# A change to a kernel

A Trainium2 kernel in raw Bass. Each change is traced through the code before it is run; then its result is given, and at the end why.

## The inputs

From the reference program:

~~~python
D_MODEL = 1024
BATCH = 1
SEQ = 512
DEPTH = 1
CTX_LEN = 256
GRID_W = 64
EPS = 1e-6
N_ATTN_HEADS = 8
ATTN_DH = 64
ATTN_DV = 2 * ATTN_DH
ATTN_QK_DIM = N_ATTN_HEADS * 2 * ATTN_DH
ATTN_V_DIM = N_ATTN_HEADS * ATTN_DV
ATTN_SCALE = ATTN_DH ** -0.5
ATTN_QBLOCK = 128
ROPE_THETA = 10000.0
ROPE_AXIS_DIM = ATTN_DH // 2
D_SSD = D_MODEL
SSD_HEADDIM = 64
SSD_HEADS = D_SSD // SSD_HEADDIM
SSD_GROUPS = 4
SSD_HPG = SSD_HEADS // SSD_GROUPS
SSD_STATE = 128
SSD_CONV_W = 3
SSD_CHUNK = 64
XBC_DIM = D_SSD + 2 * SSD_GROUPS * SSD_STATE
IN_SPLITS = (ATTN_QK_DIM, 2 * ATTN_QK_DIM, 2 * ATTN_QK_DIM + ATTN_V_DIM, 2 * ATTN_QK_DIM + ATTN_V_DIM + D_SSD, 2 * ATTN_QK_DIM + ATTN_V_DIM + D_SSD + XBC_DIM, 2 * ATTN_QK_DIM + ATTN_V_DIM + D_SSD + XBC_DIM + 2 * SSD_HEADS)
IN_COLS = IN_SPLITS[-1] + 2 * D_MODEL
N_EXPERTS = 64
EXPERT_FF = 256
SHARED_FF = 256
TOP_K = 8
N_EXPERT_GROUPS = 8
TOPK_GROUPS = 4
ROUTED_SCALE = 2.5
MOE_BLOCK = 128
DEPTH_2 = 2
N_MIXERS = 2
def setup_inputs(seed=0):
    out = dict(first_inputs(seed))
    for name, value in second_inputs(seed + 1).items():
        if name != "x":
            out[name + "_2"] = value
    return out
def setup_inputs(seed=0):
    import zlib
    import numpy as np
    out = dict(_drawn_inputs(seed))
    spreads = {}
    factors = {'lam_k2': 2.834,
     'd_skip': 2.707,
     'attn_norm_2': 2.748,
     'ffn_norm_2': 2.686,
     'a_q_norm_2': 8.0,
     'a_k_norm_2': 8.0,
     'b_gate_bias_f_2': 4.282,
     'b_gate_bias_b_2': 3.745,
     'b_out_norm_2': 6.084}
    for name, (base, spread) in spreads.items():
        noise = np.random.default_rng([zlib.crc32(name.encode()), seed]).standard_normal(out[name].shape)
        drawn = base * np.exp(spread * noise) if base else spread * noise
        out[name] = jnp.asarray(drawn.astype(out[name].dtype))
    for name, factor in factors.items():
        out[name] = (out[name] * factor).astype(out[name].dtype)
    return out
~~~

## The kernel

This version passes the check below. Parts that the changes do not touch are left out, as marked.

~~~python
from collections import Counter
from contextlib import ExitStack
import concourse.bass as bass
from concourse import mybir
from concourse.alu_op_type import AluOpType as ALU
ACT = mybir.ActivationFunctionType
AX = mybir.AxisListType
F32 = mybir.dt.float32
F32R = mybir.dt.float32r
BF16 = mybir.dt.bfloat16
I32 = mybir.dt.int32
U32 = mybir.dt.uint32
P = 128
D = 1024
KT = D // P
T = 512
TC = 256
TA = T + TC
TT = T // P
AT = TA // P
# ... lines 21 to 23 left out
E_N, E_F = 64, 256
# ... lines 25 to 40 left out
CH_DIL = CH_SH + 3
CH_DILO = CH_DIL + 36
# ... lines 43 to 51 left out
SPLIT = [c for first, n in RUNS.items() for c in range(first, first + n)]
LO_APART = (CH_FF0, CH_FF1)
VEC = {}
def _cols():
    at = 0
    for name, n in [("cc", 16), ("b_ada", 48), ("g_pre_mix", 8), ("g_post_mix", 8), ("g_pre_ffn", 8),
# ... lines 58 to 60 left out
        VEC[name] = (at, n)
        at += n
    return at
NVEC = _cols()
CONSTS = ["ident", "ones", "pair", "triu", "tril", "triu_strict", "gtriu", "gtril"]
# ... lines 66 to 75 left out
    "sh_silu", "rt_experts", "rt_turned", "rt_hot", "rt_listed", "rt_rows",
    "dt_act_link", "context_rebuilt", "dve_link", "wdt_hi", "wdt_lo", "dt_rows", "dt_rows_out", "dt_exps", "xbc_rebuilt", "ssd_skip", "ssd_cxw", "ssd_cstatemm", "ssd_cstate",
    "st_sq", "st_acc", "st_sums", "st_ln", "st_rs", "st_normed", "st_full_v", "st_full_s", "ada_gain",
# ... lines 79 to 85 stand in the diff
    "gla_zeroed", "lg_ln", "lg_out", "lg_rstd", "lg_silu", "lg_sq", "lg_sums", "lin_abs", "lin_evac",
    "lin_exp", "lin_gate", "lin_ln", "lin_raw", "lin_z", "lin_zt",
    "ff0_gated", "ff0_prod", "ff1_gated", "ff1_prod", "fn_sq", "fn_acc", "fn_hi", "fn_lo", "fn_ss", "fn_ln", "fn_rs",
# ... lines 89 to 95 left out
def two_blocks(nc, wstream, x_t, ctx_t, vecs, consts, rope_t, gmask_t, dmask_t, iota_t, w_dt, w_router,
               we_gu, we_down, w_z, w_gate_fb, h2, ys, x_saved, out_t, dbg, stop):
    ctx = ExitStack()
    with ctx:
        def sb(name, shape, dt=F32):
            return ctx.enter_context(nc.sbuf_tensor(name, shape, dt))
        made = {}
        def sem(name):
            if name in MOE_SEMS:
                name = BLOCK1_SEMS[6 + MOE_SEMS.index(name)]
            if name in BLOCK2_SEMS:
                name = BLOCK1_SEMS[BLOCK2_SEMS.index(name)]
            if name not in made:
                made[name] = ctx.enter_context(nc.semaphore(name))
            return made[name]
# ... lines 111 to 130 left out
        ps = ctx.enter_context(nc.psum_tensor("ps", [P, 8, 512], F32))
        pf = ps[:, :, :].rearrange("p b n -> p (b n)")
        def bank(b, n=512, off=0):
            return pf[:, b * 512 + off:b * 512 + off + n]
        def view(at, *dims):
            n = 1
            for d in dims:
                n *= d
            ap = arena[:, at:at + n]
            if len(dims) == 2:
                return ap.rearrange("p (a b) -> p a b", b=dims[1])
            if len(dims) == 3:
                return ap.rearrange("p (a b c) -> p a b c", b=dims[1], c=dims[2])
            return ap
# ... lines 145 to 149 left out
        def split(ap, *dims):
            if len(dims) == 2:
                return ap.rearrange("p (a b) -> p a b", b=dims[1])
            return ap.rearrange("p (a b c) -> p a b c", b=dims[1], c=dims[2])
        def v(name, a=0, n=None):
            at, m = VEC[name]
            return vec[:, at + a:at + a + (m if n is None else n)]
        C = {name: cst[:, i, :] for i, name in enumerate(CONSTS)}
        XT = view(0, KT, T)
        HT = view(4096, KT, T)
        R = 8192
# ... lines 161 to 184 left out
        def whalf(c, part):
            first = run_of(c)
# ... lines 187 to 189 left out
        def chunk_hi(act, c):
            arrived(act, c)
            if c - 2 >= run_of(c):
                act.wait_ge(sem("chunk_done"), c - 1)
            act.activation(whalf(c, 0), ring[:, c % NSLOT, :], ACT.Copy).then_inc(sem("chunk_hi"), 1)
        def chunk_lo(pool, c):
            pool.wait_ge(sem("chunk_hi"), SPLIT.index(c) + 1)
# ... lines 197 to 200 left out
        def product(pe, out, c, at, rhs, start, stop, n=P):
# ... lines 202 to 211 left out
        class Halved:
# ... lines 213 to 217 left out
            def high(self, act, i):
                act.activation(self.hi[i], self.src[i], ACT.Copy).then_inc(sem(self.name + "_hi"), 1)
# ... lines 220 to 247 left out
        def ada_scalar(act):
            act.wait_ge(sem("loaded"), 32)
            act.activation(cs[:, :, :], split(v("cc"), KT, 2), ACT.Silu).then_inc(sem("ada_silu"), 1)
            load_exp_ln(act)
            act.wait_ge(sem("lam_dots"), 1)
            act.activation(small[:, 2:4], small[:, 0:2], ACT.Exp).then_inc(sem("lam_exp"), 1)
# ... lines 254 to 260 left out
            act.activation(ADA_OUT[:, 0:D], ADA_ROWS[:, 0:D], ACT.Copy).then_inc(sem("ada_rows"), 1)
            for x, n, m in TOKENS:
                act.wait_ge(sem("st_sums"), m + 1)
                act.activation(RSTD[m], bank(6 + m, n), ACT.Ln, scale=1.0 / D, bias=epst[:, :]).then_inc(sem("st_ln"), 1)
                act.wait_ge(sem("st_ln"), m + 1)
                act.activation(RSTD[m], RSTD[m], ACT.Exp, scale=-0.5).then_inc(sem("st_rs"), 1)
            act.wait_ge(sem("chunk_done"), CH_ADA + 8)
            act.activation(ADA_OUT[:, D:2 * D], ADA_ROWS[:, D:2 * D], ACT.Copy).then_inc(sem("ada_rows"), 1)
            chunk_hi(act, CH_QKV)
        def ada_tensor(pe):
            def turn(half):
                pe.wait_ge(sem("ada_rows"), half + 1)
                for m in range(8 * half, 8 * half + 8):
                    mm = pe.matmul(bank(5, 2, 2 * m), ADA_OUT[:, m * P:m * P + P], C["ident"][0:2, 0:2],
                                   start=True, stop=True)
                return mm
            pe.wait_ge(sem("ada_silu"), 1)
            for n in range(8):
# ... lines 279 to 286 left out
                if n == 6:
                    for x, w, m in TOKENS:
                        pe.wait_ge(sem("st_acc"), 7 * m + 7)
                        pe.matmul(bank(6 + m, w), C["ones"], SQ_TOTAL[m], start=True, stop=True).then_inc(sem("st_sums"), 1)
            turn(1).then_inc(sem("mod_columns"), 1)
# ... lines 292 to 295 left out
            dve.tensor_tensor(fold[:, :], C["ident"][:, 0:E_N], C["ident"][:, E_N:P], ALU.add)
# ... lines 297 to 325 left out
                              ALU.add).then_inc(sem("mod_used"), 1)
            dve.wait_ge(sem("mod_used"), 16 * MOD_GROUPS + 1)
# ... lines 328 to 422 left out
        def swap_halves(sp, dst, src, done):
            for to in range(0, P, 32):
                at = to + 32 if to % 64 == 0 else to - 32
# ... lines 426 to 549 left out
        SC = small[:, 8:40]
        def da_tensor(pe):
            def scores(n, c):
                h, qt = divmod(n, TT)
                if n >= 1:
                    pe.wait_ge(sem("da_exp"), 2 * (n - 1) + c + 1)
                q = Q[64 * c:64 * c + 64, h, qt * P:qt * P + P]
                pe.matmul(bank(2 * c), q, K[64 * c:64 * c + 64, h, 0:512], start=True, stop=True)
                pe.matmul(bank(2 * c + 1, 256), q, K[64 * c:64 * c + 64, h, 512:TA], start=True,
                          stop=True).then_inc(sem("da_scores"), 1)
            def turn(n):
                if n >= 1:
                    pe.wait_ge(sem("da_turned"), n)
                pe.wait_ge(sem("da_diff"), n + 1)
                for t in range(AT):
                    mm = pe.transpose(bank(4, P, t * P), prob(n, 0)[:, t * P:t * P + P], C["ident"])
                mm.then_inc(sem("da_turn"), 1)
            def values(h):
                pe.wait_ge(sem("da_turned"), 4 * h + 4)
                if h >= 1:
                    pe.wait_ge(sem("da_head"), h)
                for t in range(AT):
                    mm = pe.matmul(bank(6), V[:, t, h * P:h * P + P], wT(h)[:, t, :], start=(t == 0),
                                   stop=(t == AT - 1))
                mm.then_inc(sem("da_values"), 1)
# ... lines 575 to 603 left out
                dve.reciprocal(s[:, 6:8], s[:, 4:6]).then_inc(sem("da_recip"), 1)
                dve.wait_ge(sem("da_recip"), n + 1)
# ... lines 606 to 628 left out
        def da_scalar(act):
            def turned(n):
                h, qt = divmod(n, TT)
                act.wait_ge(sem("da_turn"), n + 1)
                if h >= 2 and qt == 0:
                    act.wait_ge(sem("da_values"), h - 1)
                if n == TT:
                    act.wait_ge(sem("context_rebuilt"), 1)
                act.activation(wT(h)[:, :, qt * P:qt * P + P], split(bank(4, TA), AT, P),
                               ACT.Copy).then_inc(sem("da_turned"), 1)
# ... lines 639 to 649 left out
            def exponent(n, c):
                s = SC[:, 16 * (n % 2):16 * (n % 2) + 16]
                act.wait_ge(sem("da_bias"), 2 * n + c + 1)
                if n >= 2:
                    act.wait_ge(sem("da_turn"), n - 1)
                act.activation(prob(n, c), pf[:, 1024 * c:1024 * c + TA], ACT.Exp, scale=0.125,
                               bias=s[:, 2 + c:3 + c], accum_out=s[:, 4 + c:5 + c]).then_inc(sem("da_exp"), 1)
# ... lines 657 to 718 left out
        def part(a, j, base, n, lo, hi):
            at = base + j * n
            return a[:, at + lo:at + hi]
        def xbc_scalar(act):
# ... lines 723 to 734 left out
            for ch in range(8):
# ... lines 736 to 738 left out
                for j in range(2):
                    m = 2 * ch + j
                    for first, n, base in SEGS:
                        ins = act.activation(XBC[:, m, first:first + n], part(acc(ch), j, base, n, 0, n), ACT.Identity,
                                             scale=v("conv_w", 16 + m, 1), bias=v("conv_b", m, 1))
# ... lines 744 to 863 left out
        def ssd_tensor(pe):
# ... lines 865 to 876 left out
            def rows(m, q):
# ... lines 878 to 887 left out
            def turn(i, t, with_b):
                tok = slice(t * P, t * P + P)
                for j in range(KT):
                    mm = pe.transpose(bank(0, P, j * P), XBC[:, j, tok], C["ident"])
                mm.then_inc(sem("ssd_xturn"), 1)
                if with_b:
                    for g in range(SSD_G):
                        mm = pe.transpose(bank(2, P, g * P), XBC[:, 8 + g, tok], C["ident"])
                    mm.then_inc(sem("ssd_bturn"), 1)
            def context_state(t, d):
# ... lines 898 to 903 left out
                for g in range(SSD_G):
                    mm = pe.matmul(bank(4 + 2 * d + g // 2, 256, (g % 2) * 256), CBTOK[t][:, g * P:g * P + P],
                                   CXW[d][:, g * 256:g * 256 + 256], start=(t == 0 and g % 2 == 0), stop=(t == 1),
                                   skip_group_check=True)
                mm.then_inc(sem("ssd_cstatemm"), 1)
            def output(m):
                d = STEPS[m][0]
                for h in range(SSD_H):
                    if h % 8 == 0:
                        pe.wait_ge(sem("ssd_decay"), 2 * m + h // 8 + 1)
                        pe.wait_ge(sem("ssd_ce"), 2 * m + h // 8 + 1)
                    o = bank(half_bank(m, 0), P, (h // 2) * P)[64 * (h % 2):64 * (h % 2) + 64, :]
                    pe.matmul(o, XDT[:, 64 * h:64 * h + 64], DM[:, h, :], start=True, stop=False)
                    mm = pe.matmul(o, STATE[d][:, 64 * h:64 * h + 64], EC[:, h, :], start=False, stop=True)
                mm.then_inc(sem("ssd_ymm"), 1)
# ... lines 919 to 1186 left out
                sp.wait_ge(sem("mod_used"), 16 * q)
# ... lines 1188 to 1198 left out
                        dve.tensor_scalar(MOD_SUM[i], w, x, None, ALU.mult).then_inc(sem("mod_used"), 1)
                    else:
                        dve.wait_ge(sem("mod_used"), 16 * q + 2 * k + i - 1)
                        dve.scalar_tensor_tensor(MOD_SUM[i], w, x, MOD_SUM[i], ALU.mult,
                                                 ALU.add).then_inc(sem("mod_used"), 1)
        def mod_group_tensor(pe, q):
            pe.wait_ge(sem("mod_used"), 16 * (q + 1))
# ... lines 1206 to 1323 left out
        BEI = view(K0 + 32, MAXBLK).bitcast(I32)
# ... lines 1325 to 1377 left out
        def rt_tensor(pe):
            for k in range(KT):
                rows = slice(E_N * (k % 2), E_N * (k % 2) + E_N)
# ... lines 1381 to 1410 left out
            pe.matmul(bank(5, MAXBLK)[0:1], BECOL, C["ident"][:, 0:MAXBLK], start=True, stop=True).then_inc(sem("rt_turned"), 1)
# ... lines 1412 to 1517 left out
        def moe_sync(sp):
# ... lines 1519 to 1528 left out
            first = [sp.value_load(BEI[0:1, s:s + 1], min_val=0, max_val=E_N - 1) for s in range(2)]
# ... lines 1530 to 1559 left out
        def moe_tensor(pe):
            def turn(s):
                for k in range(KT):
                    mm = pe.transpose(bank(2 * s, P, k * P), XB[s][:, k * P:k * P + P], C["ident"])
                mm.then_inc(sem(f"moe_turn{s}"), 1)
# ... lines 1565 to 1616 left out
            for s in range(2):
                pe.wait_ge(sem(f"moe_x{s}"), 16)
                turn(s)
                pe.transpose(bank(6 + s, P), C["ident"], C["ident"]).then_inc(sem(f"moe_x_free{s}"), 1)
# ... lines 1621 to 1624 left out
        def moe_scalar(act):
            def high(s, j, loaded):
                act.wait_ge(sem(f"moe_w{s}{j}"), loaded)
                act.activation(expert_hi(s, j), expert_raw(s, j), ACT.Copy).then_inc(sem("moe_gu_hi"), 1)
            def turned(s, n):
                act.wait_ge(sem(f"moe_turn{s}"), n)
                act.activation(XBT[s][0], pf[:, 1024 * s:1024 * s + 1024], ACT.Copy).then_inc(sem(f"moe_xt_hi{s}"), 1)
# ... lines 1632 to 1634 left out
            def pair_of_blocks(i, back):
# ... lines 1636 to 1641 left out
                act.activation(HIDT[0], bank(6, 256), ACT.Copy).then_inc(sem("moe_hidt0"), 1)
# ... lines 1643 to 1647 left out
                act.activation(YO[0], pf[:, 0:1024], ACT.Copy).then_inc(sem("moe_y0"), 1)
                act.activation(small[:, 60:61], epst[:, :], ACT.Copy).then_inc(sem("moe_y_full0"), 1)
# ... lines 1650 to 1661 left out
        def moe_vector(dve):
# ... lines 1663 to 1666 left out
            def turned(s, n):
                dve.wait_ge(sem(f"moe_xt_hi{s}"), n)
                dve.tensor_tensor(XBT[s][1], pf[:, 1024 * s:1024 * s + 1024], XBT[s][0].bitcast(F32),
                                  ALU.subtract).then_inc(sem(f"moe_xt{s}"), 1)
# ... lines 1671 to 1673 left out
            def pair_of_blocks(i, back):
# ... lines 1675 to 1688 left out
                dve.tensor_copy(YO[1], pf[:, 1024:2048]).then_inc(sem("moe_y1"), 1)
# ... lines 1690 to 1741 left out
        def gather_tensor(pe):
# ... lines 1743 to 1748 left out
            for t in range(TT):
                pe.wait_ge(sem("g_used"), 8 * t + 8)
                for j in range(KT):
                    mm = pe.matmul(bank(j, P, t * P), H2TOK[:, t, j * P:j * P + P], C["ident"], start=False,
                                   stop=(t == TT - 1), skip_group_check=True)
            chunk_done(mm)
        def gather_scalar(act):
            act.wait_ge(sem("chunk_done"), CH_SH + 3)
            for j in range(KT):
                act.activation(F[:, j, :], bank(j), ACT.Copy)
# ... lines 1759 to 1761 left out
        OD = view(R, KT, T)
        def dq(hq, g):
            return view(R + 4096 + 9216 * (hq % 2) + 3072 * g, 2, T)
        def dk(hq, g):
            return view(R + 5120 + 9216 * (hq % 2) + 3072 * g, 2, T)
        def dv(hq, g):
            return view(R + 6144 + 9216 * (hq % 2) + 3072 * g, TT, 256)
# ... lines 1769 to 1807 stand in the diff
                sp.wait_ge(sem("dil_qn"), n + 1)
                swap_halves(sp, DSW, DQN, "dil_swapped")
        def dil_tensor(pe):
            def project(h, aside=None):
                hq, g, s, j = dil_half(h)
                c = CH_DIL + h // 2
                before = dil_norm(h - 1) if h else None
                def between(eighth):
                    if eighth == 2 and aside is not None:
                        aside()
                    if eighth == 4 and before is not None:
# ... lines 1819 to 1821 left out
                if h >= 2:
                    pe.wait_ge(sem("dil_evac"), h - 1)
# ... lines 1824 to 1839 left out
                if j == 0:
                    mm.then_inc(sem("dil_half"), 1)
                else:
                    chunk_done(mm)
            def pair_sums(n, h):
                pe.wait_ge(sem("dil_sq_lo"), n + 1)
                if n >= 1:
# ... lines 1847 to 1899 stand in the diff
                before, n = dil_norm(h - 1) if h else None, dil_norm(h)
                if before is not None:
                    rstd(before)
                if j == 0:
                    act.wait_ge(sem("dil_half"), h // 2 + 1)
                else:
                    act.wait_ge(sem("chunk_done"), CH_DIL + h // 2 + 1)
                    if h // 2 + 2 < 36:
                        chunk_hi(act, CH_DIL + h // 2 + 2)
                if n is None:
                    act.activation(dv(hq, g)[:, 2 * j:2 * j + 2, :].rearrange("p a b -> p (a b)"), bank(5 + h % 2),
                                   ACT.Copy).then_inc(sem("dil_evac"), 1)
                else:
                    if n >= 2:
                        act.wait_ge(sem("dil_qn"), n - 1)
                    if n >= 1:
                        act.wait_ge(sem("dil_ss"), n)
                    act.activation(DSQ, bank(5 + h % 2), ACT.Square)
                    act.activation(DSQ_HI, bank(5 + h % 2), ACT.Square).then_inc(sem("dil_sq"), 1)
                    act.activation(DRAWS[n % 2], bank(5 + h % 2), ACT.Copy).then_inc(sem("dil_evac"), 1)
            def rstd(n):
                act.wait_ge(sem("dil_ss"), n + 1)
                if n >= 1:
                    act.wait_ge(sem("dil_qn"), n)
# ... lines 1924 to 1961 stand in the diff
            for h in range(4 * NH):
                n = dil_norm(h)
                if n is not None:
                    pool.wait_ge(sem("dil_qn"), n + 1)
                    if n >= 1:
                        pool.wait_ge(sem("dil_out"), n)
                    pool.tensor_tensor(DCO, DQN, rope[:, 0, :], ALU.mult).then_inc(sem("dil_cos"), 1)
                if h % 2 == 1 and h // 2 + 2 < 36:
                    chunk_lo(pool, CH_DIL + h // 2 + 2)
            pool.wait_ge(sem("chunk_done"), CH_DIL + 36)
# ... lines 1972 to 1978 stand in the diff
                n = dil_norm(h)
                dve.wait_ge(sem("dil_rstd"), n + 1)
                if n >= 1:
                    dve.wait_ge(sem("dil_cos"), n)
                dve.scalar_tensor_tensor(DQN, DRAWS[n % 2], v(("a_q_norm", "a_k_norm")[s], g, 1), DRS,
                                         ALU.mult, ALU.mult).then_inc(sem("dil_qn"), 1)
            def square_low(h):
                n = dil_norm(h)
                dve.wait_ge(sem("dil_sq"), n + 1)
                dve.tensor_tensor(DSQ_LO, DSQ, DSQ_HI.bitcast(F32), ALU.subtract).then_inc(sem("dil_sq_lo"), 1)
            def rotated(h):
                hq, g, s, j = dil_half(h)
                n = dil_norm(h)
                dve.wait_ge(sem("dil_swapped"), 64 * (n + 1))
                dve.tensor_tensor(DSW, DSW, rope[:, 1, :], ALU.mult).then_inc(sem("dil_sin"), 1)
# ... lines 1994 to 2015 stand in the diff
                if h >= 2 and dil_norm(h - 2) is not None:
                    rotated(h - 2)
                if dil_norm(h - 1) is not None:
# ... lines 2019 to 2043 stand in the diff
        RS = view(R + 32256, T)
        ZT, WG = rope[:, 0, :], rope[:, 1, :]
        RCOL = small[:, 40:44]
        class Scaled:
# ... lines 2048 to 2051 left out
            def high(self, act, k):
                self.ready(act, k)
                act.activation(self.halves[0][k], XT[:, k, :], ACT.Identity, scale=self.gain(k)).then_inc(sem("fn_hi"), 1)
            def square(self, act, k):
                if k >= 2:
                    act.wait_ge(sem("fn_acc"), 7 * self.m + max(1, k - 2))
                elif self.m:
# ... lines 2059 to 2075 left out
            def sums(self, pe, at):
                pe.wait_ge(sem("fn_acc"), 7 * self.m + 7)
                pe.matmul(at, C["ones"], SQ_SUM, start=True, stop=True).then_inc(sem("fn_ss"), 1)
            def rstd(self, act, at):
                act.wait_ge(sem("fn_ss"), self.m + 1)
                act.activation(RS, at, ACT.Ln, scale=1.0 / D, bias=epst[:, :]).then_inc(sem("fn_ln"), 1)
                act.wait_ge(sem("fn_ln"), self.m + 1)
                act.activation(RS, RS, ACT.Exp, scale=-0.5).then_inc(sem("fn_rs"), 1)
            def scale_ready(self, eng):
                eng.wait_ge(sem("fn_rs"), self.m + 1)
        def project_out(name, base, at, hi_at):
# ... lines 2087 to 2101 left out
            def source_high(act, k):
                act.activation(hi[k], src[:, k, :], ACT.Copy).then_inc(sem(name + "_hi"), 1)
# ... lines 2104 to 2130 left out
        def swiglu(f, base, scaled, banks_free):
# ... lines 2132 to 2176 left out
            def scalar(act, after=None, next_chunk=None):
                load_exp_ln(act)
                scaled.rstd(act, bank(7))
                for part, (first, tiles, t0) in enumerate(parts):
                    for n in range(tiles):
# ... lines 2182 to 2186 left out
                        act.activation(FHL[0][n], FU[n % 2], ACT.Copy).then_inc(S("hid_hi"), 1)
# ... lines 2188 to 2200 left out
            def vector(dve, after=None):
                sums = 0
                scaled.scale_ready(dve)
                for part, (first, tiles, t0) in enumerate(parts):
# ... lines 2205 to 2208 left out
                    for n in range(tiles):
                        dve.wait_ge(sem("chunk_done"), first + n + 1)
# ... lines 2211 to 2222 left out
                    for o, b in enumerate(down_ends(tiles)):
                        if b % 16 == 15:
                            dve.wait_ge(sem("chunk_done"), first + tiles + b // 16 + 1)
# ... lines 2226 to 2238 left out
        LH = HHL
# ... lines 2240 to 2249 left out
        def lin_tensor(pe):
# ... lines 2251 to 2260 left out
            for n in range(8):
# ... lines 2262 to 2274 left out
                else:
                    for t in range(TT):
                        for k in range(KT):
                            tokens = [half[k][:, t * P:t * P + P] for half in LH]
# ... lines 2279 to 2290 left out
        def lin_scalar(act):
# ... lines 2292 to 2298 left out
            for n in range(8):
# ... lines 2300 to 2310 left out
                if n >= 4:
                    for t in range(TT):
                        ins = act.activation(LV[:, t, (n - 4) * 256:(n - 3) * 256], acc2(n)[:, t * 256:t * 256 + 256], ACT.Copy,
                                             scale=RCOL[:, t:t + 1])
# ... lines 2315 to 2318 left out
        def lin_vector(dve):
            la = LA.rearrange("p a b c -> p (a b c)")
            def evacuate(n):
                dve.wait_ge(sem("chunk_done"), CH_GLA + n + 1)
                dst = (LQ, LK)[n // 2][:, 2 * (n % 2):2 * (n % 2) + 2, :]
                dve.tensor_tensor(dst, split(acc2(n), 2, T), RS.unsqueeze(1).to_broadcast([P, 2, T]),
                                  ALU.mult).then_inc(sem("lin_evac"), 1)
# ... lines 2326 to 2394 left out
        def gla_tensor(pe):
# ... lines 2396 to 2423 left out
            def states(h):
# ... lines 2425 to 2427 left out
                for x, (d, i) in enumerate(KVS):
                    c = ORDER[d][i]
                    rows = slice(64 * (c % 2), 64 * (c % 2) + 64)
# ... lines 2431 to 2436 left out
            def output(h):
                pe.wait_ge(sem("gla_summed"), h + 1)
                pe.wait_ge(sem("gla_state"), len(KVS) * (h + 1))
                for t in range(TT):
                    o = bank(4 + t // 2, 256, (t % 2) * 256)
                    pe.matmul(o, AMS[:, t, :], LV[:, t, h * 256:h * 256 + 256], start=(t % 2 == 0), stop=False,
                              skip_group_check=True)
                    steps = [(c, d) for c in (2 * t, 2 * t + 1) for d in range(2) if c != ORDER[d][0]]
                    for c, d in steps:
                        mm = pe.matmul(o[64 * (c % 2):64 * (c % 2) + 64, :], QTLS[h % 2][d][:, c * GC:c * GC + GC],
                                       SIN[d][:, c, :], start=False, stop=(t % 2 == 1 and (c, d) == steps[-1]),
                                       skip_group_check=True)
                mm.then_inc(sem("gla_omm"), 1)
# ... lines 2450 to 2462 left out
        def gla_vector(dve):
# ... lines 2464 to 2485 left out
            def masks(h):
# ... lines 2487 to 2493 left out
                for odd in range(2):
                    rows = slice(64 * odd, 64 * odd + 64)
# ... lines 2496 to 2514 left out
        def gla_scalar(act):
# ... lines 2516 to 2544 left out
            act.activation(OG[:, 2 * GH - 2:2 * GH, :], split(bank(6, 1024), 2, T), ACT.Copy).then_inc(sem("gla_o"), 1)
# ... lines 2546 to 2579 left out
        def lgate_scalar(act):
            def rstd(g):
                act.wait_ge(sem("lg_sums"), g + 1)
                act.activation(LR[g], bank(6 + g % 2), ACT.Ln, scale=1.0 / 256, bias=epst[:, :]).then_inc(sem("lg_ln"), 1)
                act.wait_ge(sem("lg_ln"), g + 1)
                act.activation(LR[g], LR[g], ACT.Exp, scale=-0.5).then_inc(sem("lg_rstd"), 1)
# ... lines 2586 to 2731 left out
def program(nc, a, out_t, dbg=None, stop=None):
# ... lines 2733 to 2735 left out
    two_blocks(nc, a["wstream"], a["x_t"], a["ctx_t"], a["vecs"], a["consts"], a["rope_t"], a["gmask_t"],
               a["dmask_t"], a["iota_t"], a["w_dt"], a["w_router"], a["we_gu"], a["we_down"], a["w_z"],
               a["w_gate_fb"], h2, ys, x_saved, out_t, dbg, stop)
def _tables(np):
# ... lines 2740 to 2744 left out
    consts = np.stack(mats, axis=1).astype(np.float32)
    def cs(ang):
        ang = np.concatenate([ang, ang, ang, ang], axis=-1)
        sign = np.where(np.arange(P) % 64 < 32, -1.0, 1.0)[:, None]
        return np.stack([np.cos(ang).T, sign * np.sin(ang).T], axis=1).astype(np.float32)
    t = np.arange(T, dtype=np.float32)
    inv1 = np.float32(10000.0) ** (-np.arange(0, 32, 2, dtype=np.float32) / np.float32(32))
    ang1 = np.concatenate([np.floor(t / 64)[:, None] * inv1, (t % 64)[:, None] * inv1], axis=-1)
# ... lines 2753 to 2755 left out
    s, q = i[:, None] % 64, np.arange(64)[None, :]
    gmask = np.stack([s <= q, s > q], axis=1).astype(np.uint32)
    big = np.float32(-1e30)
# ... lines 2759 to 2765 stand in the diff
    import numpy as np
    import concourse.bacc as bacc
    from concourse.bass_utils import run_bass_kernel_spmd as launch
# ... lines 2769 to 2775 left out
    def ffn(gu, down):
        gu, out, t0 = chunks(gate_up(gu)), [], 0
        for n in FF_PARTS:
            b = down[t0 * P:(t0 + n) * P].reshape(n, P, 2, 4, P)
            first, last = b[:, :, 0].transpose(0, 2, 1, 3), b[:, :, 1].transpose(2, 0, 1, 3)
            b = np.concatenate([first.reshape(-1, P, P), last.reshape(-1, P, P)]).reshape(-1, 16, P, P)
            out += [gu[t0:t0 + n], b.transpose(0, 2, 1, 3).reshape(-1, P, CHW)]
            t0 += n
        return np.concatenate(out)
# ... lines 2785 to 2788 left out
    merge = np.stack([w.reshape(D, 4, 256) for w in (wg[:, :D], wa, wg[:, D:], wsd)], axis=2).reshape(D, -1)
# ... lines 2790 to 2816 left out
    consts, rope1, rope2, gmask, dmask = _tables(np)
# ... lines 2818 to 2844 left out
~~~

## The check

Each version is built for the chip and then run in the instruction-level simulator with its race detector on. The run must end, and the outputs must be finite and agree with the reference within bounds. A version can fail by a data race, a semaphore race, a deadlock, NaN or inf, wrong values, a read of memory that it has not written, or a refusal by the build. The simulator fills memory that was never written with NaN and refuses most reads of bytes that still belong to an earlier tile.

## Change 1, to the kernel above

~~~diff
--- before.py
+++ after.py
@@ -79,7 +79,7 @@
 )
 BLOCK2_SEMS = (
     "dil_proj", "dil_proj_hi", "dil_proj_lo", "gla_proj", "gla_proj_hi", "gla_proj_lo",
-    "dil_bias", "dil_cos", "dil_evac", "dil_exp", "dil_half", "dil_ln", "dil_o", "dil_out", "dil_prob",
+    "dil_bias", "dil_cos", "dil_evac", "dil_first", "dil_exp", "dil_half", "dil_ln", "dil_o", "dil_out", "dil_prob",
     "dil_pv", "dil_qn", "dil_recip", "dil_rstd", "dil_scores", "dil_sin", "dil_ss", "dil_turn",
     "dil_turned", "gla_attn", "gla_b", "gla_diff", "gla_eb", "gla_ekend", "gla_enb", "gla_k", "gla_kend",
     "gla_kturn", "gla_kturned", "gla_kv", "gla_last", "gla_masked", "gla_o", "gla_omm", "gla_q", "gla_state", "gla_summed",
@@ -1769,39 +1769,56 @@
         DH = (rounded_rows(R + 22528, KT), rounded_rows(4096, KT))
         DRAW, DQN, DCO, DSQ, DRS = (view(R + 26624 + 512 * b, T) for b in range(5))
         DSW = view(R + 32256, T)
-        dmask = split(view(R + 29184, 1536).bitcast(BF16), 4, TA)
-        DPB = [view(R + 30720, TA), view(R + 4096, TA)]
-        DPT = [view(R + 31488, AT, P), view(R + 4096 + TA, AT, P)]
+        LAST = 24
+        DPAIRS = 32
+        DPB = {(0, 0): view(R + 30720, TA), (0, 1): view(R + 4096, TA), (1, 0): view(R + 8192, TA), (1, 1): view(R + 9728, TA)}
+        DPT = {(0, 0): view(R + 31488, AT, P), (0, 1): view(R + 4096 + TA, AT, P),
+               (1, 0): view(R + 8192 + TA, AT, P), (1, 1): view(R + 9728 + TA, AT, P)}
+        DPT_EARLY = view(R + 3072, AT, P)
+        dmask_flat = view(R + 29184, 1536).bitcast(BF16)
+        dmask_turned = view(R + 33408, TA // 2).bitcast(BF16)
         DRAWS = (DRAW, view(R + 32768, T))
         DSQ_HI, DSQ_LO, PAIR = rounded(R + 33792, T), rounded(R + 34304, T), rounded(R + 33280, P)
         WZ = wrt[:, :, :].rearrange("p a b -> p (a b)")[:, 0:KT * 48]
         def dil_load_gpsimd(pool):
             pool.dma_start(rope[:, :, :], rope_t[1]).then_inc(sem("dil_loaded"), 16)
-            pool.dma_start(dmask, dmask_t).then_inc(sem("dil_loaded"), 16)
+            pool.dma_start(dmask_flat, dmask_t[:, 0:4 * TA]).then_inc(sem("dil_loaded"), 16)
+            pool.dma_start(dmask_turned, dmask_t[:, 4 * TA:5 * TA]).then_inc(sem("dil_loaded"), 16)
             pool.dma_start(WZ, w_z).then_inc(sem("dil_loaded"), 16)
             pool.dma_start(x_saved, XT).then_inc(sem("dil_loaded"), 16)
-            pool.wait_ge(sem("dil_loaded"), 64)
+            pool.wait_ge(sem("dil_loaded"), 80)
         norm(XT, T, None, lambda k: v("attn_norm", k, 1), halves=DH, phases4=True)
         phases[-1]["gpsimd"] = dil_load_gpsimd
         def acc2(n):
             return pf[:, (n % 2) * 1024:(n % 2) * 1024 + 1024]
-        NH, NU_Q = 18, 16
+        NH = 18
         def dil_half(h):
             return h // NH, h % NH // 6, h % 6 // 2, h % 2
         def dil_norm(h):
             hq, g, s, j = dil_half(h)
             return None if s == 2 else 12 * hq + 4 * g + 2 * s + j
-        def dil_share(u):
-            x = u % NU_Q
-            return range(NH * (u // NU_Q + 1) + x * NH // NU_Q, NH * (u // NU_Q + 1) + (x + 1) * NH // NU_Q)
-        LAST = 3 * NU_Q
-        DU = 4 * NU_Q
-        def dil_unit(u):
-            return u // NU_Q, (u // 4) % 4, u % 4
-        def score_bank(u):
-            return 5 * score_pair(u)
-        def score_pair(u):
-            return 1 if u >= LAST and u % 2 else 0
+        def dil_share(p):
+            x = p % 8
+            return list(range(NH * (p // 8 + 1) + x * NH // 8, NH * (p // 8 + 1) + (x + 1) * NH // 8))
+        def dil_pair(p):
+            return p // 8, (p // 4) % 2, p % 4
+        def dil_set(p):
+            return p % 2 if p >= LAST else 0
+        def dil_probs(p, c):
+            return DPB[dil_set(p), c if p >= LAST else 0]
+        def dil_turned(p, c):
+            return DPT_EARLY if c == 1 and p < LAST else DPT[dil_set(p), c]
+        def dil_scores(p, c):
+            at = 2560 * dil_set(p) + TA * c
+            return pf[:, at:at + TA]
+        def dil_mask(p, c):
+            r = p % 4
+            if c == 0:
+                return dmask_flat[:, TA * r:TA * r + TA]
+            return dmask_turned if r == 0 else dmask_flat[:, TA * r - 256:TA * r + 512]
+        DTURN = pf[:, 1536:1536 + TA]
+        def dil_values(p):
+            return pf[:, 2304:2304 + P]
         def dil_swap(sp, h):
             n = dil_norm(h)
             if n is not None:
@@ -1847,53 +1864,68 @@
                     pe.wait_ge(sem("dil_ln"), n)
                 pe.matmul(bank(7), PAIR, DSQ_HI, start=True, stop=False)
                 pe.matmul(bank(7), PAIR, DSQ_LO, start=False, stop=True).then_inc(sem("dil_ss"), 1)
-            def scores(u):
-                hq, hl, r = dil_unit(u)
-                rows, j, b = slice(64 * (hl % 2), 64 * (hl % 2) + 64), hl // 2, score_bank(u)
-                if u % NU_Q == 0:
+            def scores(p):
+                hq, j, r = dil_pair(p)
+                if p % 8 == 0:
                     pe.wait_ge(sem("dil_out"), 12 * hq + 12)
                     pe.wait_ge(sem("dil_evac"), NH * hq + NH)
-                if u >= 1:
-                    pe.wait_ge(sem("dil_exp"), u if u <= LAST else u - 1)
-                pe.matmul(bank(b), dq(hq, 0)[rows, j, r * P:r * P + P], dk(hq, 0)[rows, j, :], start=True, stop=True)
-                for g in (1, 2):
-                    mm = pe.matmul(bank(b + 1, P, P * (g - 1)), dq(hq, g)[rows, j, r * P:r * P + P],
-                                   dk(hq, g)[rows, j, r * P:r * P + P], start=True, stop=True)
-                mm.then_inc(sem("dil_scores"), 1)
-            def turn(u):
-                pe.wait_ge(sem("dil_prob"), u + 1)
-                if u >= 1:
-                    pe.wait_ge(sem("dil_turned"), u)
+                if p >= 1:
+                    pe.wait_ge(sem("dil_exp"), 2 * p if p <= LAST else 2 * p - 2)
+                def one(c, g, at):
+                    rows, tokens = slice(64 * c, 64 * c + 64), slice(r * P, r * P + P)
+                    keys = dk(hq, g)[rows, j, :] if g == 0 else dk(hq, g)[rows, j, tokens]
+                    out = dil_scores(p, c)[:, at:at + (T if g == 0 else P)]
+                    return pe.matmul(out, dq(hq, g)[rows, j, tokens], keys, start=True, stop=True)
+                one(0, 1, 512)
+                one(0, 2, 640).then_inc(sem("dil_first"), 1)
+                one(1, 0, 256)
+                one(0, 0, 0).then_inc(sem("dil_scores"), 1)
+                pe.wait_ge(sem("dil_first"), p + 1)
+                one(1, 1, 0)
+                one(1, 2, P).then_inc(sem("dil_scores"), 1)
+            def turn(p, c):
+                n = 2 * p + c
+                pe.wait_ge(sem("dil_prob"), n + 1)
+                if n >= 1:
+                    pe.wait_ge(sem("dil_turned"), n)
+                if c == 0 and p >= 1:
+                    pe.wait_ge(sem("dil_o"), p)
                 for t in range(AT):
-                    mm = pe.transpose(bank(2, P, t * P), DPB[score_pair(u)][:, t * P:t * P + P], C["ident"])
+                    mm = pe.transpose(DTURN[:, t * P:t * P + P], dil_probs(p, c)[:, t * P:t * P + P], C["ident"])
                 mm.then_inc(sem("dil_turn"), 1)
-            def values(u):
-                hq, hl, r = dil_unit(u)
-                pe.wait_ge(sem("dil_turned"), u + 1)
-                if u % 8 == 0 and u:
-                    pe.wait_ge(sem("dil_o"), u // 8)
-                o = pf[64 * (hl % 2):64 * (hl % 2) + 64, 2048 + r * P:2048 + r * P + P]
-                for t in range(AT):
-                    val = (dv(hq, 0)[:, t, 64 * hl:64 * hl + 64] if t < TT
-                           else dv(hq, t - TT + 1)[:, r, 64 * hl:64 * hl + 64])
-                    mm = pe.matmul(o, val, DPT[score_pair(u)][:, t, :], start=(t == 0), stop=(t == AT - 1))
-                mm.then_inc(sem("dil_pv"), 1)
+            def values(p):
+                hq, j, r = dil_pair(p)
+                pe.wait_ge(sem("dil_turned"), 2 * p + 2)
+                for x in range(AT):
+                    for c in range(2):
+                        hl = 2 * j + c
+                        t = x if c == 0 else (x + TT) % AT
+                        val = (dv(hq, 0)[:, t, 64 * hl:64 * hl + 64] if t < TT
+                               else dv(hq, t - TT + 1)[:, r, 64 * hl:64 * hl + 64])
+                        mm = pe.matmul(dil_values(p)[64 * c:64 * c + 64, :], val, dil_turned(p, c)[:, x, :],
+                                       start=(x == 0), stop=(x == AT - 1), skip_group_check=True)
+                        if x == AT - 1:
+                            mm.then_inc(sem("dil_pv"), 1)
             for h in range(NH):
                 project(h)
-            for u in range(LAST):
-                scores(u)
-                for i, h in enumerate(dil_share(u)):
-                    project(h, (lambda: values(u - 1)) if u and i == 0 else None)
-                turn(u)
+            for p in range(LAST):
+                share = dil_share(p)
+                scores(p)
+                project(share[0], (lambda: values(p - 1)) if p else None)
+                turn(p, 0)
+                for h in share[1:]:
+                    project(h)
+                turn(p, 1)
             values(LAST - 1)
             scores(LAST)
-            for u in range(LAST, DU):
-                if u + 1 < DU:
-                    scores(u + 1)
-                if u > LAST:
-                    values(u - 1)
-                turn(u)
-            values(DU - 1)
+            for p in range(LAST, DPAIRS):
+                if p > LAST:
+                    values(p - 1)
+                if p + 1 < DPAIRS:
+                    scores(p + 1)
+                for c in range(2):
+                    turn(p, c)
+            values(DPAIRS - 1)
         def dil_scalar(act):
             def evacuate(h):
                 hq, g, s, j = dil_half(h)
@@ -1924,38 +1956,48 @@
                 act.activation(DRS, bank(7), ACT.Ln, scale=1.0 / 64, bias=epst[:, :]).then_inc(sem("dil_ln"), 1)
                 act.wait_ge(sem("dil_ln"), n + 1)
                 act.activation(DRS, DRS, ACT.Exp, scale=-0.5).then_inc(sem("dil_rstd"), 1)
-            def turned(u):
-                act.wait_ge(sem("dil_turn"), u + 1)
-                if u >= 1:
-                    act.wait_ge(sem("dil_pv"), u if u <= LAST else u - 1)
-                act.activation(DPT[score_pair(u)].rearrange("p a b -> p (a b)"), bank(2, TA),
-                               ACT.Copy).then_inc(sem("dil_turned"), 1)
-            def exponent(u):
-                s = SC[:, 4 * (u % 2):4 * (u % 2) + 4]
-                act.wait_ge(sem("dil_bias"), u + 1)
-                if u >= 1:
-                    act.wait_ge(sem("dil_turn"), u if u <= LAST else u - 1)
-                act.activation(DPB[score_pair(u)], bank(score_bank(u), TA), ACT.Exp, scale=-1.0,
+            def turned(p, c):
+                act.wait_ge(sem("dil_turn"), 2 * p + c + 1)
+                if 1 <= p <= LAST:
+                    act.wait_ge(sem("dil_pv"), 2 * p)
+                elif p >= LAST + 2:
+                    act.wait_ge(sem("dil_pv"), 2 * p - 2)
+                act.activation(dil_turned(p, c).rearrange("p a b -> p (a b)"), DTURN, ACT.Copy).then_inc(sem("dil_turned"), 1)
+            def exponent(p, c):
+                n = 2 * p + c
+                s = SC[:, 4 * (n % 4):4 * (n % 4) + 4]
+                act.wait_ge(sem("dil_bias"), 2 * p + 2)
+                if 1 <= n <= 2 * LAST:
+                    act.wait_ge(sem("dil_turn"), n)
+                elif p >= LAST + 2:
+                    act.wait_ge(sem("dil_turn"), n - 3)
+                act.activation(dil_probs(p, c), dil_scores(p, c), ACT.Exp, scale=-1.0,
                                bias=s[:, 1:2], accum_out=s[:, 2:3]).then_inc(sem("dil_exp"), 1)
             chunk_hi(act, CH_DIL)
             chunk_hi(act, CH_DIL + 1)
             act.activation(PAIR, C["pair"], ACT.Copy)
             for h in range(NH):
                 evacuate(h)
-            for u in range(LAST):
-                if u:
-                    turned(u - 1)
-                exponent(u)
-                for h in dil_share(u):
+            for p in range(LAST):
+                share = dil_share(p)
+                if p:
+                    turned(p - 1, 1)
+                exponent(p, 0)
+                evacuate(share[0])
+                turned(p, 0)
+                exponent(p, 1)
+                for h in share[1:]:
                     evacuate(h)
-            turned(LAST - 1)
-            for u in range(LAST, DU):
-                exponent(u)
-                if u > LAST:
-                    turned(u - 1)
-                if u in (LAST + 1, LAST + 3):
-                    chunk_hi(act, CH_DILO + (u - LAST) // 2)
-            turned(DU - 1)
+            turned(LAST - 1, 1)
+            for p in range(LAST, DPAIRS):
+                for c in range(2):
+                    exponent(p, c)
+                    if p > LAST:
+                        turned(p - 1, c)
+                if p in (LAST + 4, LAST + 5):
+                    chunk_hi(act, CH_DILO + p - LAST - 4)
+            for c in range(2):
+                turned(DPAIRS - 1, c)
         def dil_gpsimd(pool):
             chunk_lo(pool, CH_DIL)
             chunk_lo(pool, CH_DIL + 1)
@@ -1972,7 +2014,7 @@
             pool.dma_start(XT, x_saved).then_inc(sem("dil_loaded"), 16)
             chunk_lo(pool, CH_DILO)
             chunk_lo(pool, CH_DILO + 1)
-            pool.wait_ge(sem("dil_loaded"), 80)
+            pool.wait_ge(sem("dil_loaded"), 96)
         def dil_vector(dve):
             def normed(h):
                 hq, g, s, j = dil_half(h)
@@ -1994,22 +2036,25 @@
                 dve.wait_ge(sem("dil_sin"), n + 1)
                 dve.wait_ge(sem("dil_cos"), n + 1)
                 dve.tensor_tensor((dq, dk)[s](hq, g)[:, j, :], DSW, DCO, ALU.add).then_inc(sem("dil_out"), 1)
-            def masked_max(u):
-                s = SC[:, 4 * (u % 2):4 * (u % 2) + 4]
-                a = bank(score_bank(u), TA)
-                dve.wait_ge(sem("dil_scores"), u + 1)
-                dve.tensor_tensor_reduce(a, a, dmask[:, u % 4, :], -0.125, 3e38, ALU.add, ALU.min,
+            def masked_max(p, c):
+                n = 2 * p + c
+                s = SC[:, 4 * (n % 4):4 * (n % 4) + 4]
+                a = dil_scores(p, c)
+                dve.wait_ge(sem("dil_scores"), 2 * p + 2)
+                dve.tensor_tensor_reduce(a, a, dil_mask(p, c), -0.125, 3e38, ALU.add, ALU.min,
                                          s[:, 1:2]).then_inc(sem("dil_bias"), 1)
-            def probs(u):
-                s = SC[:, 4 * (u % 2):4 * (u % 2) + 4]
-                dve.wait_ge(sem("dil_exp"), u + 1)
+            def probs(p, c):
+                n = 2 * p + c
+                s = SC[:, 4 * (n % 4):4 * (n % 4) + 4]
+                dve.wait_ge(sem("dil_exp"), n + 1)
                 dve.reciprocal(s[:, 3:4], s[:, 2:3]).then_inc(sem("dil_recip"), 1)
-                dve.wait_ge(sem("dil_recip"), u + 1)
-                dve.tensor_scalar(DPB[score_pair(u)], DPB[score_pair(u)], s[:, 3:4], None, ALU.mult).then_inc(sem("dil_prob"), 1)
-            def output(q):
-                dve.wait_ge(sem("dil_pv"), 8 * q + 8)
-                dve.tensor_copy(OD[:, q, :].rearrange("p (u r) -> p r u", r=4),
-                                split(bank(4), 4, P)).then_inc(sem("dil_o"), 1)
+                dve.wait_ge(sem("dil_recip"), n + 1)
+                dve.tensor_scalar(dil_probs(p, c), dil_probs(p, c), s[:, 3:4], None, ALU.mult).then_inc(sem("dil_prob"), 1)
+            def output(p):
+                hq, j, r = dil_pair(p)
+                dve.wait_ge(sem("dil_pv"), 2 * p + 2)
+                dve.tensor_copy(OD[:, 2 * hq + j, :].rearrange("p (u r) -> p r u", r=4)[:, r, :],
+                                dil_values(p)).then_inc(sem("dil_o"), 1)
             def step(h, with_square=True):
                 if with_square and dil_norm(h - 1) is not None:
                     square_low(h - 1)
@@ -2019,25 +2064,34 @@
                     normed(h - 1)
             for h in range(1, NH):
                 step(h)
-            for u in range(LAST):
-                first = dil_share(u)[0]
-                if dil_norm(first - 1) is not None:
-                    square_low(first - 1)
-                masked_max(u)
-                probs(u)
-                if u % 8 == 0 and u:
-                    output(u // 8 - 1)
-                for h in dil_share(u):
-                    step(h, h != first)
-            output(LAST // 8 - 1)
-            masked_max(LAST)
-            for u in range(LAST, DU):
-                if u + 1 < DU:
-                    masked_max(u + 1)
-                probs(u)
-                if u % 8 == 0 and u > LAST:
-                    output(u // 8 - 1)
-            output(DU // 8 - 1)
+            for p in range(LAST):
+                share = dil_share(p)
+                if dil_norm(share[0] - 1) is not None:
+                    square_low(share[0] - 1)
+                for c in range(2):
+                    masked_max(p, c)
+                probs(p, 0)
+                if p:
+                    output(p - 1)
+                step(share[0], False)
+                if dil_norm(share[0]) is not None:
+                    square_low(share[0])
+                probs(p, 1)
+                step(share[1], False)
+                for h in share[2:]:
+                    step(h)
+            output(LAST - 1)
+            for c in range(2):
+                masked_max(LAST, c)
+            for p in range(LAST, DPAIRS):
+                for c in range(2):
+                    probs(p, c)
+                if p > LAST:
+                    output(p - 1)
+                for c in range(2):
+                    if p + 1 < DPAIRS:
+                        masked_max(p + 1, c)
+            output(DPAIRS - 1)
         phases.append(dict(tensor=dil_tensor, scalar=dil_scalar, vector=dil_vector, gpsimd=dil_gpsimd))
         SQB = [view(R + 30720 + 512 * i, T) for i in range(2)]
         SQ_SUM = view(R + 31744, T)
@@ -2759,7 +2813,7 @@
     m0 = [np.where(np.abs(phased[None, :] - (4 * i + r)[:, None]) <= 64, 0, big) for r in range(4)]
     m1 = np.where(np.abs(i[None, :] - i[:, None]) <= 64, 0, big)
     m2 = np.where((i[None, :] - i[:, None]) % 4 == 0, 0, big)
-    dmask = np.concatenate([m for r in range(4) for m in (m0[r], m1, m2)], axis=1)
+    dmask = np.concatenate([m for r in range(4) for m in (m0[r], m1, m2)] + [m1, m2, m0[0]], axis=1)
     return consts, cs(ang1), cs(ang2), gmask, dmask
 def kernel(**inputs):
     import ml_dtypes
~~~

### Trace

1. Hunks in order.
- Hunk 1: adds the semaphore name `dil_first` to `BLOCK2_SEMS`.
- Hunk 2: `DPB` and `DPT` get four buffers each. New are `DPT_EARLY` at R+3072, `dmask_turned` at R+33408 and a fifth load (wait 80). Scores sit at `pf` 2560·set + 768·c, `DTURN` at 1536..2304, values at 2304..2432.
- Hunk 3: tensor `scores`, `turn` and `values` work per head pair, `scores` on row tiles 0 and 64, using `dil_first`.
- Hunk 4: scalar `turned` and `exponent` per (p, c), four `SC` slots, `chunk_hi` moved to p = 28, 29.
- Hunk 5: final `dil_loaded` wait becomes 96.
- Hunks 6, 7: vector `masked_max`, `probs`, `output` and their loop order.
- Hunk 8: the host mask grows to 5·TA columns.

2. Semaphore name. `sem` maps through `BLOCK1_SEMS[BLOCK2_SEMS.index(name)]`, so later names shift by one. The length of `BLOCK1_SEMS` is left out. Load counts: five loads give 80, the reload of XT gives 96; both agree.

3. Banks. Set 0: c=0 covers columns 0..768 (bank 0, lower half of bank 1); c=1 covers 768..1536 (upper half of bank 1, bank 2). `DTURN` is bank 3 and the lower half of bank 4; values lie in bank 4. Set 1 covers 2560..4096, banks 5 to 7. Each matmul output stays inside one bank: `one(1, 0, 256)` writes 1024..1536.

4. Do two row tiles write one bank at once? The Trainium skill, "PSUM — Partial Sum Buffer", says different row tiles must not access one bank at the same time.
- Bank 1 gets `one(0, 1, 512)` and `one(0, 2, 640)` from rows 0..63, then `one(1, 1, 0)` and `one(1, 2, P)` from rows 64..127. `pe.wait_ge(sem("dil_first"), p + 1)` stands between.
- Bank 2 has only row tile 64, bank 0 only row tile 0.
- The next pair's scores wait on `dil_exp`.

5. Do ScalarE, VectorE and TensorE meet in bank 1?
- `masked_max` waits `dil_scores` ≥ 2p+2, the last score matmul. The same page states that matmuls complete in program order.
- `exponent` waits `dil_bias` ≥ 2p+2, after both in-place masks.
- `scores(p)` for p ≤ 24 waits `dil_exp` ≥ 2p, both exponents of p−1. For p=26 it waits 50, covering n=48, 49 of pair 24, the previous user of set 0.
- p=25 first uses banks 5 to 7 and waits `dil_exp` 48. `exponent(23, 1)` precedes `evacuate(70)` and `evacuate(71)`, so that wait alone leaves the projections' banks open. But `scores(24)` waited `dil_evac` 72 and `dil_out` 48, which follow all evacuations and the last `rstd` read of bank 7.

6. Bank 4 is shared by `DTURN` and values.
- `values(p)` waits `dil_turned` 2p+2, so ScalarE has finished reading both turns. No turn of p+1 is issued before `values(p)`, early (aside in `project(share[0])`) or late.
- `turn(p, 0)` waits `dil_o` ≥ p, so `output(p−1)` has finished reading.
- `output(p−1)` against `turned(p, 0)`: the chain `dil_o`, `dil_turn` orders them.
- `values(p)` overwriting what `output(p−1)` reads: the earlier `dil_o` wait in `turn(p, 0)` covers it.
- The two accumulation groups use partitions 0..63 and 64..127, different quadrants, so each `start` clears only its own bits.
- `dil_pv` waits are always even, matching two increments per pair.

7. Early loop progress, p=0, share [18, 19]. Tensor `turn(0, 0)` needs `dil_prob` 1 and vector gives it before `step(18)`. Scalar `turned(0, 0)` then `exponent(0, 1)` waits `dil_turn` 1, which protects the shared `DPB[0, 0]`; `turn(0, 0)` itself followed `probs(0, 0)`.
- `project(19)` needs `pair_sums` of h=18: `square_low(18)` is issued before `probs(0, 1)` and needs only `evacuate(18)`.
- `step(19)` runs `normed(18)`, needing `rstd` in `evacuate(19)`, reached after `exponent(0, 1)`.
- p=1, share [20, 21]: `project(20)` needs `square_low(19)`, first in vector's trip. Its aside `values(0)` needs `turned(0, 1)`, first in scalar's trip.
- p=3, share [24, 25, 26]: `step(26)` squares h=25 before `project(26)` needs it; `turn(3, 1)` comes later and `probs(3, 1)` is already done.
- p=8: `scores` waits `dil_out` 24. Halves 34, 35 are v halves, and `step(35)` rotates h=33, the last normed one. No cycle.

8. Late loop progress. Tensor: `scores(24)`, `scores(25)`, turns of 24, `values(24)`, `scores(26)`. Scalar: both exponents of 24, then `exponent(25, 0)` before `turned(24, 0)`. `exponent(25, 0)` needs `dil_bias` 52. Vector's trip 24 does `probs(24, ·)` then `masked_max(25, ·)`, needing only `scores(25)`, issued before the turns. So `turned(24, 0)` is reached and `turn(24, 1)` is released.
- Trip 25 on vector: `output(24)` needs `dil_pv` 50, from `values(24)`, needing `turned(24, 1)`, which follows `exponent(25, 1)`. All available.
- `exponent(26, 0)` needs `masked_max(26, ·)` after `output(24)`; `scores(26)` follows `values(24)`. It also waits `dil_turn` 49, which is `turn(24, 0)`; c=1 waits 50.
- `turn(25, 0)` needs `dil_o` 25, given. The last trip ends with `turned(31, ·)`, `values(31)`, `output(31)`.

9. SBUF overlaps.
- `DPT_EARLY` R+3072..3840 is `OD[:, 6]` and half of `OD[:, 7]`, written by `output(24)` onward (2·3+0 = 6). Its last reader `values(23)` precedes `values(24)`, whose `dil_pv` that output waits on.
- `DPB[0, 1]`, `DPT[0, 1]` R+4096..5632 lie in the hq-even q/k area, as do set 1's R+8192..11264; that area ends at R+13312. hq=2's last readers are `scores(23)` and `values(23)`. `exponent(24, 1)` follows `scores(24)` through `dil_bias` 50, issued after `values(23)`.
- `dmask_turned` R+33408..33792 starts where `PAIR` ends (33280+128) and ends at `DSQ_HI`. Whether the norm phase beside this load uses those words is left out.
- `SC` slots: four slots of 4 fit in 32 columns. `masked_max(p+1, c)` reuses slot n−2's, after `exponent` and `probs` of pair p−1, seen through vector's `dil_exp` waits. The accumulator rewrite in `exponent` follows `dil_bias`, after the earlier reciprocal's `dil_recip` wait.
- `DPT` reuse: `turned(26, c)` waits `dil_pv` 50, the end of `values(24)`.
- `DPB[0, 0]` at n=48 waits `dil_turn` 48.

10. Values. c=1 layout is [g1 128, g2 128, g0 512]. Mask for r ≥ 1 starts at TA·r−256: m1, m2 of block r−1, then m0[r]; r=0 uses the appended [m1, m2, m0[0]]. In `values`, x=0 gives t=4 (g1), x=1 t=5 (g2), x=2..5 t=0..3, matching. `output` writes token phase r of row 2hq+j, both heads on their partitions, as the old layout did. The DRAM declaration of `dmask_t` is left out; the 2-D slicing depends on it.

11. Weighing. No printed line gives a fault. The riskiest new access is bank 4, shared by transposes, value matmuls, ScalarE and VectorE; `pe.wait_ge(sem("dil_o"), p)` and `pe.wait_ge(sem("dil_turned"), 2 * p + 2)` close it. Open points are unseen: the semaphore list length, the norm phase beside `dmask_turned` and the shape of `dmask_t`. The version should pass.

Verdict before the run: it passes the check (chance of passing: 66 in 100).

### Result

The version passed the check. It also gave the right result on a Trainium2 chip.

## Why change 1 passed

A near version failed with a data race:

~~~text
PsumBankConflict: PSUM bank conflict (core 0): Activation READ(ps) and the earlier DVE WRITE(ps) both use PSUM bank 1, partitions 0-31, and nothing orders them: the earlier instruction is DVE instruction #1541 and engine Activation is only synchronized with DVE instructions through #1540.
[cut]
~~~

From that version to this one:

~~~diff
--- before.py
+++ after.py
@@ -1819,5 +1819,5 @@
         DTURN = pf[:, 1536:1536 + TA]
         def dil_values(p):
-            return pf[:, 2304 + P * (p % 2):2304 + P * (p % 2) + P]
+            return pf[:, 2304:2304 + P]
         def dil_swap(sp, h):
             n = dil_norm(h)
@@ -1889,4 +1889,6 @@
                 if n >= 1:
                     pe.wait_ge(sem("dil_turned"), n)
+                if c == 0 and p >= 1:
+                    pe.wait_ge(sem("dil_o"), p)
                 for t in range(AT):
                     mm = pe.transpose(DTURN[:, t * P:t * P + P], dil_probs(p, c)[:, t * P:t * P + P], C["ident"])
@@ -1895,6 +1897,4 @@
                 hq, j, r = dil_pair(p)
                 pe.wait_ge(sem("dil_turned"), 2 * p + 2)
-                if p >= 2:
-                    pe.wait_ge(sem("dil_o"), p - 1)
                 for x in range(AT):
                     for c in range(2):
@@ -1920,8 +1920,8 @@
             scores(LAST)
             for p in range(LAST, DPAIRS):
+                if p > LAST:
+                    values(p - 1)
                 if p + 1 < DPAIRS:
                     scores(p + 1)
-                if p > LAST:
-                    values(p - 1)
                 for c in range(2):
                     turn(p, c)
@@ -1967,5 +1967,5 @@
                 n = 2 * p + c
                 s = SC[:, 4 * (n % 4):4 * (n % 4) + 4]
-                act.wait_ge(sem("dil_bias"), n + 1)
+                act.wait_ge(sem("dil_bias"), 2 * p + 2)
                 if 1 <= n <= 2 * LAST:
                     act.wait_ge(sem("dil_turn"), n)
@@ -2072,10 +2072,10 @@
                     masked_max(p, c)
                 probs(p, 0)
+                if p:
+                    output(p - 1)
                 step(share[0], False)
                 if dil_norm(share[0]) is not None:
                     square_low(share[0])
                 probs(p, 1)
-                if p:
-                    output(p - 1)
                 step(share[1], False)
                 for h in share[2:]:
@@ -2086,9 +2086,10 @@
             for p in range(LAST, DPAIRS):
                 for c in range(2):
-                    if p + 1 < DPAIRS:
-                        masked_max(p + 1, c)
                     probs(p, c)
                 if p > LAST:
                     output(p - 1)
+                for c in range(2):
+                    if p + 1 < DPAIRS:
+                        masked_max(p + 1, c)
             output(DPAIRS - 1)
         phases.append(dict(tensor=dil_tensor, scalar=dil_scalar, vector=dil_vector, gpsimd=dil_gpsimd))
~~~

The two heads of a pair share a PSUM bank. In set 0, `dil_scores(p, 0)` covers columns 0..768 and `dil_scores(p, 1)` covers 768..1536, so both hold half of bank 1 (512..1024). `masked_max` rewrites each range in place on VectorE, and `exponent` reads it on ScalarE.

The Trainium skill, "PSUM — Partial Sum Buffer", gives the rule: two engines must not access one bank and quadrant at once, even on disjoint columns. The message applies the same rule.

The line that holds is `act.wait_ge(sem("dil_bias"), 2 * p + 2)`. At p=0 it waits for 2, so both masks finish before either exponent reads. The near version had `act.wait_ge(sem("dil_bias"), n + 1)`, which for `exponent(0, 0)` waits for 1: only `masked_max(0, 0)` is ordered, while `masked_max(0, 1)` writes the upper half of bank 1. That fits the message: Activation reads bank 1, synchronized through DVE #1540, and the unordered write is the next one, #1541. The pair is likely `exponent(p, 0)` against `masked_max(p, 1)`; the message gives no p.

The kernel before the change waited `u + 1` safely, because each unit's scores had banks to themselves (`bank(score_bank(u), TA)`), with one mask per unit.

The trace in hindsight. Step 5 decided it: "`exponent` waits `dil_bias` ≥ 2p+2, after both in-place masks" is the line the near version lacked. Step 11 ranked bank 4 as riskiest; the near run failed in bank 1, so a bank 4 fault is not shown by any run.

In step 9, "reuses slot n−2's" holds with n = 2p + c of the loop's pair p: `masked_max(p+1, c)` has its own n two higher, and the slot is `n % 4`, so its previous user is four before that, in pair p−1. The "q/k area" named in step 9 also holds v: `dv(hq, 1)` for even hq is R+9216..10240, inside set 1's range, and `values(23)`, which the step names, is its last reader.

Steps 2, 9 and 10 rested on left-out lines: the length of `BLOCK1_SEMS`, the norm phase beside `dmask_turned`, and the declaration of `dmask_t`. The pass settles all three for this version.

To carry over. When a change packs two score ranges so that they share a PSUM bank, check that the reading engine waits for the other engine's last access to that bank, not only for the write of its own columns.
